# A change to a kernel

A Trainium2 kernel in Tile. Each change is traced through the code before it is run; then its result is given, and at the end why.

## The inputs

From the reference program:

~~~python
D_MODEL = 1024
BATCH = 1
SEQ = 1024
DEPTH = 1
CHUNK = 64
N_BRANCH = 4
D_MIX = 512
LRU_BLOCKS = 8
LRU_BLOCK = D_MIX // LRU_BLOCKS
LRU_CONV = 4
LRU_C = 8.0
SCONV_WIDTH = 3
RWKV_HEAD = 64
RWKV_HEADS = D_MIX // RWKV_HEAD
DECAY_LORA = 64
ICLR_LORA = 64
GATE_LORA = 128
GN_EPS = RWKV_HEAD * 1e-5
ATT_HEAD = 64
ATT_HEADS = D_MIX // ATT_HEAD
LEFT_CHUNKS = 8
BAND = (LEFT_CHUNKS + 1) * CHUNK
REL_CLIP = 128
NEG_INF = -1e30
D_FF = 4 * D_MODEL
D_PLE = 256
ALPHA = (2 * DEPTH) ** 0.25
BETA = (8 * DEPTH) ** -0.25
LN_EPS = 1e-5
COLS_A = 2 * D_MIX
COLS_B = 3 * D_MIX
COLS_C = 3 * D_MIX + DECAY_LORA + ICLR_LORA + GATE_LORA
COLS_D = 3 * D_MIX
IN_COLS = COLS_A + COLS_B + COLS_C + COLS_D
IN_SPLITS = (COLS_A, COLS_A + COLS_B, COLS_A + COLS_B + COLS_C)
RWKV_SPLITS = (D_MIX, 2 * D_MIX, 3 * D_MIX, 3 * D_MIX + DECAY_LORA, 3 * D_MIX + DECAY_LORA + ICLR_LORA)
kernel_name = 'hybrid_gated_streaming_encoder'
_first_inputs = setup_inputs
~~~

The reference program's inputs, by name, type and shape:

~~~text
x: float32 [1, 1024, 1024]
p: float32 [1, 1, 1024, 256]
w_in: float32 [1, 1024, 5888]
lru_conv_w: float32 [1, 4, 512]
lru_conv_b: float32 [1, 512]
lru_wr: float32 [1, 8, 64, 64]
lru_br: float32 [1, 512]
lru_wi: float32 [1, 8, 64, 64]
lru_bi: float32 [1, 512]
lru_lambda: float32 [1, 512]
sconv_w: float32 [1, 3, 512]
rwkv_mu: float32 [1, 1792]
rwkv_w0: float32 [1, 512]
rwkv_w2: float32 [1, 64, 512]
rwkv_a0: float32 [1, 512]
rwkv_a2: float32 [1, 64, 512]
rwkv_g2: float32 [1, 128, 512]
rwkv_k_k: float32 [1, 512]
rwkv_k_a: float32 [1, 512]
rwkv_r_k: float32 [1, 8, 64]
rwkv_gn_g: float32 [1, 512]
rwkv_gn_b: float32 [1, 512]
rel_bias: float32 [8, 257]
w_branch: float32 [1, 4, 512, 1024]
w_gate: float32 [1, 4, 1024, 1024]
b_gate: float32 [1, 4, 1024]
w_out: float32 [1, 1024, 1024]
ln1_g: float32 [1, 1024]
ln1_b: float32 [1, 1024]
w_ff1: float32 [1, 1024, 4096]
w_ff2: float32 [1, 4096, 1024]
w_ple: float32 [1, 256, 1024]
w_ple_gate: float32 [1, 1024, 1024]
b_ple_gate: float32 [1, 1024]
ln2_g: float32 [1, 1024]
ln2_b: float32 [1, 1024]
~~~

## The kernel

This version passes the check below. Parts that the changes do not touch are left out, as marked.

~~~python
import math
from contextlib import ExitStack
import numpy as np
import concourse.bass as bass
import concourse.tile as tile
from concourse import mybir
from concourse._compat import with_exitstack
F32 = mybir.dt.float32
F32R = mybir.dt.float32r
AF = mybir.ActivationFunctionType
ALU = mybir.AluOpType
AX = mybir.AxisListType
PSUM = bass.MemoryType.PSUM
DRAM = bass.MemoryType.DRAM
EH = 0.5 * math.exp(-0.5)
GN_EPS = 64e-5
LN_EPS = 1e-5
ALPHA = 2 ** 0.25
SQ2PI = math.sqrt(2.0 / math.pi)
def consts_np():
    P = 128
    i = np.arange(P)
    r, c = i[:, None], i[None, :]
    c64 = c[:, :64]
    strict, incl = (r % 64) < c64, (r % 64) <= c64
    lv = [(((r // (2 * z)) == (c // (2 * z))) & ((r // z) == (c // z) + 1))[:, (np.arange(P) // z) % 2 == 0] for z in (1, 2, 4, 8, 16, 32)]
    ones = (r // 64) == (c // 64)
    d1 = np.zeros((P, 260))
    d1[:, ::65] = 1
    return np.concatenate([np.eye(P), strict, incl] + lv + [ones, d1], 1).astype(np.float32)
C_A, C_Q, C_LV = 0, 64, 128
C_ON = C_LV + 384
C_D1 = C_ON + 128
C_N = C_D1 + 260
PB = {"g": 2, "r0": 1, "r1": 1, "q": 2, "o": 1, "s": 1}
class Rwkv:
    PTAG = {"pt": "r", "py": "r", "p12": "r", "po": "o", "px": "s", "pss": "s", "pp": "s", "py2": "s"}
    BUFS = {t: 2 for t in ("ar", "bk", "bkT", "AA", "Qs", "TTf", "W", "SV", "bv", "D", "zt", "gn", "wm")}
    BUFS["gg"] = 3
    ALT = ("YT", "Y", "Yo")
    def __init__(s, nc, pool, psum, ident, cst, pv, zs, ys):
        s.nc, s.pool, s.psum, s.ident, s.cst, s.pv, s.zs, s.ys = nc, pool, psum, ident, cst, pv, zs, ys
    def col(s, name, j):
        return s.pv[:, PVI[name], j:j + 1]
    def setup(s, cpool):
        nc, pv = s.nc, s.pv
        s.dec = cpool.tile([128, 4, 65], F32, name="dec")
        s.inv = cpool.tile([128, 4, 65], F32, name="inv")
        nc.gpsimd.memset(s.dec, 0.0)
        nc.gpsimd.memset(s.inv, 0.0)
        s.P = [cpool.tile([128, 2, 128], F32, name=f"P{i}") for i in range(3)]
        s.idr = cpool.tile([128, 128], F32R, name="idr")
        nc.scalar.activation(s.idr, s.ident, AF.Copy)
        s.nh = cpool.tile([128, 4], F32, name="nh4")
        nc.gpsimd.memset(s.nh, -0.5)
        s.cb = cpool.tile([128, 2], F32, name="cb")
        nc.vector.memset(s.cb[:, 0:1], -EH)
        nc.vector.memset(s.cb[:, 1:2], EH)
        s.ka = cpool.tile([128, 2, 4], F32, name="ka")
        nc.vector.tensor_scalar(s.ka[:, 0, :], pv[:, PVI['k_a'], :], 0.5, None, op0=ALU.mult)
        nc.vector.tensor_scalar(s.ka[:, 1, :], pv[:, PVI['k_a'], :], -0.5, 1.0, op0=ALU.mult, op1=ALU.add)
    def start_half(s, hf):
        for t in s.P:
            s.nc.gpsimd.memset(t, 0.0)
        s.ip = 0
    def unit(s, hf, b):
        nc, cst, ident = s.nc, s.cst, s.ident
        V, A, G, T, SY = nc.vector, nc.scalar, nc.gpsimd, nc.tensor, nc.sync
        u = f"_{hf}_{b}"
        j0 = 2 * hf
        def ps(n, w=512):
            tag = s.PTAG.get(n, "q")
            if tag == "r":
                tag += str(b % 2)
            return s.psum.tile([128, w], F32, tag=tag, name=n + u, bufs=PB[tag])
        def st(n, shape, tag=None, dt=F32):
            tag = tag or n
            if tag in s.ALT:
                tag += str(b % 2)
            return s.pool.tile(shape, dt, tag="rw_" + tag, name=n + u, bufs=s.BUFS.get(tag, 1))
        def fl(x):
            return x.rearrange("p a b -> p (a b)")
        def heads(x):
            return x.rearrange("p (h n) -> p h n", h=4)
# ... lines 85 to 98 left out
        D = st("D", [128, 4, 65])
        I = st("I", [128, 4, 65])
# ... lines 101 to 104 left out
        V.tensor_tensor_scan(fl(D), fl(dec), d1, 0.0, op0=ALU.mult, op1=ALU.add)
        V.tensor_tensor_scan(fl(I), fl(inv), d1, 0.0, op0=ALU.mult, op1=ALU.add)
        def ch(x):
            return x.rearrange("p a (c n) -> p a c n", c=2)
        def pc(x):
            return x.rearrange("p (a c) n -> p a c n", c=2)
        kk = st("kk", [128, 2, 128])
# ... lines 112 to 118 left out
        rows = (slice(64, 128), slice(0, 64))
# ... lines 120 to 129 left out
        V.tensor_tensor(km, km, k, op=ALU.mult)
        b2 = st("b2", [128, 2, 128], "tmp")
        V.scalar_tensor_tensor(b2, ta, 1.0, kk, op0=ALU.add, op1=ALU.mult)
# ... lines 133 to 147 left out
        AA = st("AA", [128, 4, 2, 64])
        Qs = st("Qs", [128, 4, 2, 64])
        mQ = cst[:, None, None, C_Q:C_Q + 64].to_broadcast((128, 2, 2, 64))
        q2 = [ps("pq"), ps("pq")]
# ... lines 152 to 169 left out
        SV = st("SV", [128, 2, 256])
# ... lines 171 to 179 left out
        W = st("W", [128, 256])
        A.activation(W, pw, AF.Copy)
        YT = st("YT", [128, 4, 128], dt=F32R)
        V.tensor_tensor(YT, Af, cst[:, None, C_ON:C_ON + 128].to_broadcast((128, 4, 128)), op=ALU.mult)
        Y = st("Y", [128, 4, 128], dt=F32R)
        def transposed(dst, src, n):
            p = ps("pt")
            for h in range(4):
                T.transpose(p[:, h * 128:h * 128 + 128], src.bitcast(F32)[:, h, :], ident)
            A.activation(dst, heads(p), AF.Copy)
        transposed(Y, YT, 0)
        for li in range(6):
# ... lines 192 to 199 left out
            p1 = ps("py", 256)
# ... lines 201 to 203 left out
            YT = st("YT", [128, 4, 128], dt=F32R)
            transposed(YT, Y, 1 + li)
        Tn, TN = Y, YT
        pr = ps("py")
# ... lines 208 to 210 left out
        R = st("R", [128, 4, 128], dt=F32R)
        V.tensor_tensor(R, heads(pr), Tn.bitcast(F32), op=ALU.subtract)
# ... lines 213 to 216 left out
        V.tensor_tensor(TTf, heads(pcr), TN.bitcast(F32), op=ALU.add)
        X = st("X", [128, 256])
        po = ps("po", 256)
        for c in range(2):
# ... lines 221 to 223 left out
            PD = st("PD", [128, 2, 128])
# ... lines 225 to 234 left out
            pp = ps("pp", 256)
# ... lines 236 to 263 left out
        G.tensor_tensor(y, y, bv, op=ALU.add)
        G.tensor_tensor(y, y, gg, op=ALU.mult)
        SY.dma_start(s.ys[j0:j0 + 2, :, tok].rearrange("t p n -> p t n"), y)
        return mark.ins
PV = ['w0', 'a0', 'k_k', 'k_a', 'r_k', 'gn_g', 'gn_b', 'cw0', 'cw1', 'cw2', 'cw3', 'cb', 'br', 'bi', 'lam', 'sw0', 'sw1', 'sw2']
PVI = {n: i for i, n in enumerate(PV)}
W_A, W_B, W_C, W_D = 0, 8, 20, 34
HP = 3000
LAG = 2
NO = 5
NZ = 10
NB = 3
SK = 0
LO = 2
L0 = 3
N0 = 4
NOB = 6
DP = 2
PF = 4
NG = 14
NH = 8
NA = 1.6
class Gemm:
    def __init__(s, nc, wpool, psum):
        s.nc = nc
        s.wpool = wpool
        s.psum = psum
    def split(s, src, hi, lo):
        s.nc.scalar.activation(hi, src, AF.Copy)
        s.nc.vector.tensor_tensor(lo, src, hi.bitcast(F32), op=ALU.subtract)
    def load(s, dram, n, name, whole=False):
        r = []
        wf = s.wpool.tile([128, n], F32, tag="wf", name="wf" + name, padded_shape=[128, 1024], bufs=2)
        s.nc.sync.dma_start(wf, dram)
        for c in range(0, n, 512):
            wh = s.wpool.tile([128, 512], F32R, tag="wh", name=f"wh{name}{c}")
            wl = s.wpool.tile([128, 512], F32R, tag="wl", name=f"wl{name}{c}")
            s.split(wf[:, c:c + 512], wh, wl)
            r += [(wh[:, k:k + 128], wl[:, k:k + 128]) for k in range(0, 512, 128)] if not whole else [(wh, wl)]
        return r
    def acc(s, ps, terms, first=True, last=True):
        n = len(terms)
        mm = s.nc.tensor.matmul
        for i, (lh, ll, rh, rl) in enumerate(terms):
            mm(ps, lh, rh, start=first and i == 0, stop=False)
            mm(ps, lh, rl, start=False, stop=False)
            mm(ps, ll, rh, start=False, stop=last and i == n - 1)
@with_exitstack
def trunk(ctx, tc, xT, xn, pT, w_in, w_gate, w_branch, w_out, w_ff1, w_ff2, w_ple, w_pg,
          pvd, mud, bgd, lrud, lora, biasd, b256, rows, cstd, mskd, out):
    nc = tc.nc
    V, A, G, T, SY = nc.vector, nc.scalar, nc.gpsimd, nc.tensor, nc.sync
    cp = ctx.enter_context(tc.tile_pool(name="cp", bufs=1))
    dr = ctx.enter_context(tc.tile_pool(name="dr", bufs=1, space=DRAM))
    wp = ctx.enter_context(tc.tile_pool(name="wp", bufs=3))
    psum = ctx.enter_context(tc.tile_pool(name="psum", bufs=2, space=PSUM))
    bp = ctx.enter_context(tc.tile_pool(name="bp", bufs=1))
    tp = ctx.enter_context(tc.tile_pool(name="tp", bufs=4))
    gm = Gemm(nc, wp, psum)
    def tmp(name):
        return tp.tile([128, 512], F32, tag="tmp", name=name)
    def ps(tag, name, w=512):
        return psum.tile([128, w], F32, tag=tag, name=name, bufs=PB[tag])
    zs = dr.tile([2, 12, 128, 1024], F32, name="zs")
    zw = dr.tile([128, 1024], F32, name="zw")
    qkv = dr.tile([3, 4, 128, 1024], F32, name="qkv")
    gsd = dr.tile([32, 128, 1024], F32, name="gsd")
    ysd = [dr.tile([4, 128, 1024], F32, name=f"ys{n}") for n in range(4)]
    xs = []
    def gemm_x(w, name, tag="g"):
        w = gm.load(w, 1024, name)
        for h in range(2):
            p = ps(tag, f"g{name}{h}")
            sl = slice(h * 512, h * 512 + 512)
            gm.acc(p, [w[k] + (xs[k][0][:, sl], xs[k][1][:, sl]) for k in range(8)])
            yield h, sl, p
    def gate(g):
        for h, sl, p in gemm_x(w_gate[g // 8, g % 8], f"gt{g}"):
            t = tmp(f"tg{g}{h}")
            A.activation(t, p, AF.Tanh, scale=0.5, bias=hbg[:, g:g + 1])
            yield h, sl, t
    def spill(g):
        for h, sl, t in gate(g):
            SY.dma_start(gsd[g, :, sl], t)
            yield 1
    spilled = [g for g in range(16) if g % 8 >= 1 + g // 8 * SK][:NG]
    with tc.tile_pool(name="mx", bufs=1) as mx:
        def t4(name, w=1024):
            return mx.tile([128, w], F32, tag="t4", name=name, bufs=6, padded_shape=[128, 1028])
        wz = mx.tile([128, 512], mybir.dt.bfloat16, tag="rw_X", name="wz")
        V.memset(wz, 0.0)
        pz = ps("s", "pz")
        for _ in range(NZ):
            T.matmul(pz, wz[:, 0:128], wz, start=True, stop=True)
        wt = [wp.tile([128, 1024], F32, tag="wf", name=f"wfc{i}", bufs=2) for i in (12, 13)]
        wf0 = [[], []]
        def first(i, c):
            wf, kw = wt[i][:, c:c + 512], [dict(name=f"w{t}c{12 + i}{c}") for t in "hl"]
            SY.dma_start(wf, w_in[W_C + 12 + i][:, c:c + 512])
            if i and c:
                wh, wl = (mx.tile([128, 512], F32R, tag=f"rw_{t}0", **k) for t, k in zip(("YT", "Y"), kw))
            else:
                wh, wl = (wp.tile([128, 512], F32R, tag=t, **k) for t, k in zip(("wh", "wl"), kw))
            gm.split(wf, wh, wl)
            wf0[i] += [(wh[:, k:k + 128], wl[:, k:k + 128]) for k in range(0, 512, 128)]
        zp = [[ps(t, f"gc{12 + i}{h}") for h in range(2)] for i, t in enumerate("gq")]
        first(0, 0)
        for k in range(8):
            xf = t4(f"xf{k}")
            SY.dma_start(xf, xT[k])
            xh = bp.tile([128, 1024], F32R, tag=f"s1_{k}", name=f"xh{k}")
            xl = bp.tile([128, 1024], F32R, tag=f"s2_{k}", name=f"xl{k}")
# ... lines 376 to 383 left out
        ident = cp.tile([128, 128], F32, name="ident")
        SY.dma_start(ident, cstd[:, 0:128])
        hbg = cp.tile([128, 32], F32, name="hbg")
        SY.dma_start(hbg, bgd)
        V.tensor_scalar(hbg, hbg, 0.5, None, op0=ALU.mult)
        nh = cp.tile([128, 4], F32, name="nh")
        G.memset(nh, -0.5)
        cst = mx.tile([128, C_N], F32, name="cst")
        SY.dma_start(cst, cstd[:, 128:])
        pv = mx.tile([128, len(PV), 4], F32, name="pv")
        SY.dma_start(pv, pvd)
        mu = mx.tile([128, 2, 14], F32, name="mu")
        SY.dma_start(mu[:, 0, :], mud)
        V.tensor_scalar(mu[:, 1, :], mu[:, 0, :], -1.0, 1.0, op0=ALU.mult, op1=ALU.add)
        hb = mx.tile([128, 2, 4], F32, name="hb")
        V.tensor_scalar(hb, pv[:, 0:2, :], 0.5, None, op0=ALU.mult)
        R = Rwkv(nc, mx, psum, ident, cst, pv, zs, ysd[2])
        R.setup(mx)
        H = (slice(0, 512), slice(512, 1024))
        def shifted(x, n, sl):
            return x[:, sl.start + n:sl.stop + n]
# ... lines 405 to 422 left out
        def low_rank(d):
            def rw(tag, name, dt=F32R):
                return mx.tile([128, 512], dt, tag="rw_" + tag, name=name, bufs=R.BUFS[tag])
# ... lines 426 to 457 left out
        def qkv_tile(i, j):
            for h, sl, p in gemm_x(w_in[W_D + 4 * i + j], f"d{i}{j}"):
                t = tmp(f"dh{i}{j}{h}")
                A.activation(t, p, AF.Copy, scale=0.125 if i == 0 else 1.0)
                SY.dma_start(qkv[i, j, :, sl], t)
        def pvc(n, j):
            return pv[:, PVI[n], j:j + 1]
        lv = mx.tile([128, 12, 4], F32, name="lv")
# ... lines 466 to 483 left out
        def lru(j):
            wri = mx.tile([128, 2, 128], F32, tag="wri", name=f"wri{j}")
# ... lines 486 to 550 left out
        def chain(*gs):
            for g in gs:
                yield from g
        def zc(tiles):
            for i in tiles:
                zc_tile(i)
                yield 2
        def halves(hf):
            return [q + 2 * hf + p for q in (0, 4, 8) for p in range(2)]
# ... lines 560 to 565 left out
        def qkvs():
            for j in range(4):
                for i in range(3):
                    qkv_tile(i, j)
                    yield 2
        oth = chain(zc(halves(1)), qkvs(), *(g for j in range(4) for g in (lru(j), sconv(j))), *(spill(g) for g in spilled[:NG - NB]))
        left = [0.0]
        def run(it, n):
            left[0] += n
            while left[0] > 0:
                w = next(it, None)
                if w is None:
                    return
                left[0] -= w
        marks = []
        for hf in range(2):
            R.start_half(hf)
            for b in range(8):
                with tc.high_priority(HP):
                    marks.append(R.unit(hf, b))
                with ExitStack() as after:
                    if len(marks) > max(LAG, L0):
                        after.enter_context(tc.issue_after(marks[-1 - LAG]))
                    run(oth, NO if len(marks) > N0 else NOB)
        run(oth, 1000)
    with tc.tile_pool(name="lt", bufs=1) as lt, ExitStack() as es:
        def slot(kind, i, shape, dt, name):
            return pools[kind].tile(shape, dt, tag=f"{kind}_{i}", name=name)
        pools = {"s3": lt, "s4": lt}
        ap = es.enter_context(tc.tile_pool(name="ap", bufs=1))
        msk = ap.tile([128, 640], F32, name="msk")
        SY.dma_start(msk, mskd)
        b2 = ap.tile([128, 8], F32, name="b2")
        SY.dma_start(b2, b256.partition_broadcast(128))
        def half(name):
            return ap.tile([128, 512], F32, tag="qk", name=name, bufs=1)
        def head(hd):
            q2, kh, kl = (ap.tile([128, 1024], F32R, tag=t, name=f"{t}{hd}", bufs=2) for t in ("q2", "kh", "kl"))
            r = hd % 2 * 64
            for g in range(2):
                sl = slice(g * 512, g * 512 + 512)
                for i in range(2):
                    t = half(f"qk{i}{hd}{g}")
# ... lines 609 to 615 left out
            bt = ap.tile([128, 256], F32, tag="bt", name=f"bt{hd}", bufs=2)
# ... lines 617 to 619 left out
        def attention(j):
# ... lines 621 to 630 left out
            ot = slot("s3", 1, [128, 1024], F32, f"ot{j}")
            def products(p, i, lo, n):
                for kx in (kh, kl):
                    T.matmul(p[:, 0:n], q2[:, i * 128:i * 128 + 128], kx[:, lo:lo + n], start=kx is kh, stop=kx is kl)
            def scores(i, par):
# ... lines 636 to 639 left out
                S = ap.tile([128, 640], F32, tag="aS", name="S" + u, bufs=1 + DP)
                sm = ap.tile([128, 6], F32, tag="sm", name="sm" + u, bufs=4)
                p2 = ps(f"r{i % 2}", "p2" + u)
# ... lines 643 to 656 left out
            def values(i, par, S, sm, n, k0):
                u = f"{j}_{i}_{par}"
                PT = ap.tile([128, 640], F32, tag="PT", name="PT" + u, bufs=2)
# ... lines 660 to 684 left out
            def retire():
                args = pend.pop(0)
                values(*args)
                if args[1] == 1 and args[0] % 4 == 3:
                    finish(args[0] // 4)
# ... lines 690 to 701 left out
        def attentions():
            heads.append(head(0))
            for j in range(4):
                yield from attention(j)
        att = attentions()
        owed = [0.0]
        def attend(n):
            owed[0] += n * NA
            n = int(owed[0])
            owed[0] -= n
            with tc.high_priority(HP):
                for _ in range(n):
                    next(att, None)
        acc = {}
        mH, mL = {}, {}
        late = list(range(24, 24 + NH))
        def gated(n, j):
            if n * 8 + j in spilled + late:
                ts = [tmp(f"tl{n}{j}{h}") for h in range(2)]
                for h, t in enumerate(ts):
                    SY.dma_start(t, gsd[n * 8 + j, :, h * 512:h * 512 + 512])
                attend(1)
                return ts
            ts = [t for _, _, t in gate(n * 8 + j)]
            attend(3)
            return ts
        attend(0)
        for g in spilled[NG - NB:]:
            attend(2)
            for _ in spill(g):
                pass
        for n in range(4):
            if n == 3:
                for g in late:
                    attend(2)
                    for _ in spill(g):
                        pass
                attend(1000)
                es.close()
                pools["s5"] = es.enter_context(tc.tile_pool(name="l2", bufs=1))
            ysp = []
            gts = {0: gated(n, 0)}
            for k in range(4):
                if n == 3 and k == 3:
                    ysp.append(ylast)
                    continue
                yf = wp.tile([128, 1024], F32, tag="wf", name=f"yf{n}{k}", bufs=2)
                SY.dma_start(yf, ysd[n][k])
                yh = slot("s4", 2 * k, [128, 1024], F32R, f"yh{n}{k}")
                yl = slot("s4", 2 * k + 1, [128, 1024], F32R, f"yl{n}{k}")
                gm.split(yf, yh, yl)
                ysp.append((yh, yl))
            for j in range(8):
                if j < 7:
                    gts[j + 1] = gated(n, j + 1)
                gt = gts.pop(j)
                wb = gm.load(w_branch[n, j], 512, f"wb{n}{j}")
                jp, jo = j // 2, j % 2
                for h in range(2):
# ... lines 761 to 769 left out
                    if n < 3:
                        G.tensor_tensor(acc[jp, h][:, jo, :], acc[jp, h][:, jo, :], gt[h], op=ALU.add)
                        continue
                    V.tensor_tensor(gt[h], acc[jp, h][:, jo, :], gt[h], op=ALU.add)
                    if jo == 0:
                        mH[jp, h] = slot("s5", 2 * jp + h, [128, 2, 512], F32R, f"mH{jp}{h}")
                        mL[jp, h] = slot("s3", 2 * jp + h, [128, 2, 512], F32R, f"mL{jp}{h}")
                    gm.split(gt[h], mH[jp, h][:, jo, :], mL[jp, h][:, jo, :])
        def slab(w, k, name):
            wf = wp.tile([128, 1024], F32, tag="wf", name=f"{name}f{k}", bufs=2)
            SY.dma_start(wf, w)
            wh = bp.tile([128, 1024], F32R, tag=f"s1_{k}", name=f"{name}h{k}")
            wl = bp.tile([128, 1024], F32R, tag=f"s2_{k}", name=f"{name}l{k}")
            gm.split(wf, wh, wl)
            return wh, wl
        def row(i, s, name):
            t = slot("s3", 8 + s, [128, 1024], F32, name)
            SY.dma_start(t, rows[i:i + 1, :].partition_broadcast(128))
            return t
        PT3 = ["g", "r0", "o", "q", "g", "r1", "s", "q"]
        def norm(v, name, g, b, o, dst=None):
            st = pools["s5"].tile([128, 2, 6], F32, tag="st", name="st" + name, bufs=2)
            mv = pools["s5"].tile([128, 5], F32, tag="mv", name="mv" + name, bufs=2)
            for h in range(2):
                V.bn_stats(st[:, h, :], v[h])
            V.bn_aggr(mv[:, 0:2], st)
            V.tensor_scalar(mv[:, 2:3], mv[:, 1:2], LN_EPS, None, op0=ALU.add)
            G.tensor_tensor(mv[:, 3:4], mv[:, 2:3], nh[:, 0:1], op=ALU.pow)
            for h in range(2):
                V.scalar_tensor_tensor(v[h], v[h], mv[:, 0:1], g[:, h * 512:h * 512 + 512], op0=ALU.subtract, op1=ALU.mult)
            for h in range(2):
                sl = slice(h * 512, h * 512 + 512)
                V.scalar_tensor_tensor(o[:, sl], v[h], mv[:, 3:4], b[:, sl], op0=ALU.mult, op1=ALU.add)
                if dst is not None:
                    SY.dma_start(dst[:, sl], o[:, sl])
        wo = [slab(w_out[k], k, "wo") for k in range(8)]
        g1, b1 = row(0, 0, "g1"), row(1, 1, "b1")
        x1 = []
        xH, xL = {}, {}
        def x1_transposed(i):
            hh, cs = i // 4, slice((i % 4) * 128, (i % 4) * 128 + 128)
            for kq in range(2):
                p = ps("gq"[kq], f"tx{i}{kq}")
                for c in range(4):
                    k = kq * 4 + c
                    T.transpose(p[:, c * 128:c * 128 + 128], x1[i][:, k * 128:k * 128 + 128], ident)
                for kp in (2 * kq, 2 * kq + 1):
                    if i % 4 == 0:
                        xH[kp, hh] = slot("s5", 2 * kp + hh, [128, 2, 512], F32R, f"x1H{kp}{hh}")
                        xL[kp, hh] = slot("s3", 2 * kp + hh, [128, 2, 512], F32R, f"x1L{kp}{hh}")
                    pp = p[:, (kp % 2) * 256:(kp % 2) * 256 + 256].rearrange("p (a b) -> p a b", a=2)
                    A.activation(xH[kp, hh][:, :, cs], pp, AF.Copy)
                    V.tensor_tensor(xL[kp, hh][:, :, cs], pp, xH[kp, hh][:, :, cs].bitcast(F32), op=ALU.subtract)
        for i in range(8):
            hh, cs = i // 4, slice((i % 4) * 128, (i % 4) * 128 + 128)
            xr = []
            for h in range(2):
                p = ps(PT3[(2 * i + h) % 8], f"wo{i}{h}")
                sl = slice(h * 512, h * 512 + 512)
                t = tmp(f"xr{i}{h}")
                SY.dma_start(t, xn[i * 128:i * 128 + 128, sl])
                A.activation(t, t, AF.Copy, scale=ALPHA)
                gm.acc(p, [(mH[k // 2, hh][:, k % 2, cs], mL[k // 2, hh][:, k % 2, cs], wo[k][0][:, sl], wo[k][1][:, sl]) for k in range(8)])
                V.scalar_tensor_tensor(t, p, 0.5, t, op0=ALU.mult, op1=ALU.add)
                xr.append(t)
            x1t = slot("s4", i, [128, 1024], F32, f"x1_{i}")
            norm(xr, f"n1{i}", g1, b1, x1t)
            x1.append(x1t)
            for t in {4: (0,), 5: (1, 2), 6: (3,)}.get(i, ()):
                x1_transposed(t)
        for i in range(4, 8):
            x1_transposed(i)
        bpl = row(4, 0, "bpl")
        pi = [0]
        def pst(name):
            pi[0] += 1
            return ps(PT3[pi[0] % 8], name)
        def embedding(n, h):
            r = n % 2 * 4
            sl = slice(h * 512, h * 512 + 512)
            wpg = []
            for k in range(0, 8, 2):
                wf = wp.tile([128, 2, 512], F32, tag="wf", name=f"pgf{k}{h}", bufs=2)
                SY.dma_start(wf, w_pg[k:k + 2, :, sl].rearrange("k p n -> p k n"))
                for i in range(2):
                    kk = k + i
                    w = bp.tile([128, 2, 512], F32R, tag=f"s{1 + kk // 4}_{r + kk % 4}", name=f"pg{kk}{h}")
                    gm.split(wf[:, i, :], w[:, 0, :], w[:, 1, :])
                    wpg.append((w[:, 0, :], w[:, 1, :]))
            wf = wp.tile([128, 2, 512], F32, tag="wf", name=f"plf{h}", bufs=2)
            SY.dma_start(wf, w_ple[:, :, sl].rearrange("k p n -> p k n"))
            wpl = []
            for k in range(2):
                w = bp.tile([128, 2, 512], F32R, tag=f"s2_{(r + 4) % 8 + 2 + k}", name=f"plw{k}{h}")
                gm.split(wf[:, k, :], w[:, 0, :], w[:, 1, :])
                wpl.append((w[:, 0, :], w[:, 1, :]))
            for i in range(8):
                hh, cs = i // 4, slice((i % 4) * 128, (i % 4) * 128 + 128)
                pf = pools["s5"].tile([128, 2, 128], F32, tag="pf", name=f"pf{i}{h}", bufs=2)
                SY.dma_start(pf, pT[:, :, i * 128:i * 128 + 128].rearrange("k p n -> p k n"))
                ph = pools["s5"].tile([128, 2, 128], F32R, tag="ph", name=f"ph{i}{h}", bufs=2)
                pl = pools["s5"].tile([128, 2, 128], F32R, tag="pl", name=f"pl{i}{h}", bufs=2)
                gm.split(pf, ph, pl)
                p = pst(f"pg{i}{h}")
                gm.acc(p, [(xH[k // 2, hh][:, k % 2, cs], xL[k // 2, hh][:, k % 2, cs]) + wpg[k] for k in range(8)])
                t = tmp(f"pt{i}{h}")
                V.tensor_tensor(t, p, bpl[:, sl], op=ALU.add)
                A.activation(t, t, AF.Tanh, scale=0.5)
                V.tensor_scalar(t, t, 0.5, 0.5, op0=ALU.mult, op1=ALU.add)
                p2 = pst(f"pl{i}{h}")
                gm.acc(p2, [(ph[:, k, :], pl[:, k, :]) + wpl[k] for k in range(2)])
                V.tensor_tensor(t, t, p2, op=ALU.mult)
                G.tensor_tensor(x1[i][:, sl], x1[i][:, sl], t, op=ALU.add)
        def feed_forward(n, fs, first=False, last=False):
            act, w2 = [], []
            for q, f in enumerate(fs):
                r = (2 * n + q) % 4
                ah = bp.tile([128, 1024], F32R, tag=f"s1_{2 * r}", name=f"ah{f}")
                al = bp.tile([128, 1024], F32R, tag=f"s1_{2 * r + 1}", name=f"al{f}")
                w1 = gm.load(w_ff1[f], 1024, f"f1{f}")
                for h in range(2):
                    sl = slice(h * 512, h * 512 + 512)
                    p = pst(f"f1{f}{h}")
                    gm.acc(p, [w1[k] + (xH[k // 2, h][:, k % 2, :], xL[k // 2, h][:, k % 2, :]) for k in range(8)])
                    t = tmp(f"rl{f}{h}")
                    A.activation(t, p, AF.Relu)
                    G.tensor_tensor(t, t, t, op=ALU.mult)
                    gm.split(t, ah[:, sl], al[:, sl])
                act.append((ah, al))
            for q, f in enumerate(fs):
                r = (2 * n + q) % 4
                wf = wp.tile([128, 1024], F32, tag="wf", name=f"w2f{f}", bufs=2)
                SY.dma_start(wf, w_ff2[f])
                wh = bp.tile([128, 1024], F32R, tag=f"s2_{2 * r}", name=f"w2h{f}")
                wl = bp.tile([128, 1024], F32R, tag=f"s2_{2 * r + 1}", name=f"w2l{f}")
                gm.split(wf, wh, wl)
                w2.append((wh, wl))
            for i in range(8):
                ts_ = slice(i * 128, i * 128 + 128)
                for h in range(2):
                    sl = slice(h * 512, h * 512 + 512)
                    p = pst(f"f2{n}{i}{h}")
                    gm.acc(p, [(act[q][0][:, ts_], act[q][1][:, ts_], w2[q][0][:, sl], w2[q][1][:, sl]) for q in range(len(fs))])
                    if first:
                        V.scalar_tensor_tensor(x1[i][:, sl], x1[i][:, sl], ALPHA, p, op0=ALU.mult, op1=ALU.add)
                    else:
                        V.tensor_tensor(x1[i][:, sl], x1[i][:, sl], p, op=ALU.add)
                if last:
                    norm([x1[i][:, 0:512], x1[i][:, 512:1024]], f"n2{i}", g2, b2_, x1[i], out[i * 128:i * 128 + 128, :])
        feed_forward(0, [0, 1], first=True)
        embedding(1, 0)
        feed_forward(2, [2, 3])
        embedding(3, 1)
        g2, b2_ = row(2, 0, "g2"), row(3, 1, "b2r")
        for g in range(2, 14):
            feed_forward(g + 2, [2 * g, 2 * g + 1])
        feed_forward(16, [28, 29, 30, 31], last=True)
def _pack(i):
    f = lambda a: np.ascontiguousarray(a, dtype=a.dtype)
    g = {n: np.asarray(a) for n, a in i.items()}
    P = 128
    d = {}
    x = g['x'][0]
    d['xT'] = f(x.T).reshape(8, P, 1024)
    d['xn'] = f(x)
    d['pT'] = f(g['p'][0, 0].T).reshape(2, P, 1024)
    def cols(w, kt):
        n = w.shape[1] // P
        return f(w.reshape(kt, P, n, P).transpose(2, 1, 0, 3)).reshape(n, P, kt * P)
    d['w_in'] = cols(g['w_in'][0], 8)
    d['w_gate'] = np.stack([cols(g['w_gate'][0, n], 8) for n in range(4)])
    d['w_branch'] = np.stack([cols(g['w_branch'][0, n], 4) for n in range(4)])
    d['w_out'] = f(g['w_out'][0]).reshape(8, P, 1024)
    d['w_ff1'] = cols(g['w_ff1'][0], 8)
    d['w_ff2'] = f(g['w_ff2'][0]).reshape(32, P, 1024)
    d['w_ple'] = f(g['w_ple'][0]).reshape(2, P, 1024)
    d['w_pg'] = f(g['w_ple_gate'][0]).reshape(8, P, 1024)
    vec = lambda a: np.asarray(a).reshape(4, P).T
    cw, sw = g['lru_conv_w'][0], g['sconv_w'][0]
    vs = [g['rwkv_w0'][0], g['rwkv_a0'][0], g['rwkv_k_k'][0], g['rwkv_k_a'][0], g['rwkv_r_k'][0], g['rwkv_gn_g'][0], g['rwkv_gn_b'][0],
          cw[0], cw[1], cw[2], cw[3], g['lru_conv_b'][0], g['lru_br'][0], g['lru_bi'][0], g['lru_lambda'][0], sw[0], sw[1], sw[2]]
    d['pvd'] = f(np.stack([vec(v) for v in vs], 1))
    d['mud'] = f(g['rwkv_mu'][0].reshape(14, P).T)
    d['bgd'] = f(g['b_gate'][0].reshape(32, P).T)
    l = np.zeros((2, 4, P, P), np.float32)
    for t, w in enumerate((g['lru_wr'][0], g['lru_wi'][0])):
        for b in range(8):
            o = (b % 2) * 64
            l[t, b // 2, o:o + 64, o:o + 64] = w[b]
    d['lrud'] = l
    lo = np.zeros((3, P, 512), np.float32)
    lo[0] = np.concatenate([g['rwkv_w2'][0]] * 2)
    lo[1] = np.concatenate([g['rwkv_a2'][0]] * 2)
    lo[2] = g['rwkv_g2'][0]
    d['lora'] = lo
    q = np.arange(P)[:, None]
    s = np.arange(256)[None, :]
    d['biasd'] = f(g['rel_bias'][:, np.clip(P + q - s, -128, 128) + 128])
    d['b256'] = f(g['rel_bias'][:, 256])
    d['rows'] = np.stack([g['ln1_g'][0], g['ln1_b'][0], g['ln2_g'][0], g['ln2_b'][0], g['b_ple_gate'][0]])
    d['cstd'] = consts_np()
    m = np.zeros((P, 640), np.float32)
    m[64:, 0:64] = -1e30
    m[0:64, 384 + 192:640] = -1e30
    d['mskd'] = m
    return d
_ORDER = ['xT', 'xn', 'pT', 'w_in', 'w_gate', 'w_branch', 'w_out', 'w_ff1', 'w_ff2', 'w_ple', 'w_pg',
          'pvd', 'mud', 'bgd', 'lrud', 'lora', 'biasd', 'b256', 'rows', 'cstd', 'mskd']
def build(nc, arrays):
    args = [nc.dram_tensor(n, arrays[n].shape, mybir.dt.from_np(arrays[n].dtype), kind="ExternalInput").ap() for n in _ORDER]
    args.append(nc.dram_tensor("out", (1024, 1024), F32, kind="ExternalOutput").ap())
    with tile.TileContext(nc, schedule_with_timeline_sim=True) as tc:
        trunk(tc, *args)
def kernel(**inputs):
    import concourse.bacc as _bacc
    from concourse.bass_utils import run_bass_kernel_spmd as _run
    nc = _bacc.Bacc("TRN2", target_bir_lowering=False, num_devices=1)
    arrays = _pack(inputs)
    build(nc, arrays)
    r = _run(nc, [arrays], core_ids=[0])
    return r.results[0]["out"].reshape(1, 1024, 1024)
~~~

## The check

Each version is built for the chip and then run in the instruction-level simulator with its race detector on. The run must end, and the outputs must be finite and agree with the reference within bounds. A version can fail by a data race, a semaphore race, a deadlock, NaN or inf, wrong values, a read of memory that it has not written, or a refusal by the build. The simulator fills memory that was never written with NaN and refuses most reads of bytes that still belong to an earlier tile. Tile gives a tile its slot at its first write; tiles of one tag take their slots in the order in which the code first writes them, while other ready work may be reordered; a deadlock over slots is found when the kernel is built.

## Change 1, to the kernel above

~~~diff
--- before.py
+++ after.py
@@ -310,7 +310,7 @@
             mm(ps, ll, rh, start=False, stop=last and i == n - 1)
 @with_exitstack
 def trunk(ctx, tc, xT, xn, pT, w_in, w_gate, w_branch, w_out, w_ff1, w_ff2, w_ple, w_pg,
-          pvd, mud, bgd, lrud, lora, biasd, b256, rows, cstd, mskd, out):
+          pvd, mud, bgd, bpd, lrud, lora, biasd, b256, rows, cstd, mskd, out):
     nc = tc.nc
     V, A, G, T, SY = nc.vector, nc.scalar, nc.gpsimd, nc.tensor, nc.sync
     cp = ctx.enter_context(tc.tile_pool(name="cp", bufs=1))
@@ -328,6 +328,7 @@
     zw = dr.tile([128, 1024], F32, name="zw")
     qkv = dr.tile([3, 4, 128, 1024], F32, name="qkv")
     gsd = dr.tile([32, 128, 1024], F32, name="gsd")
+    actd = dr.tile([32, 128, 1024], F32, name="actd")
     ysd = [dr.tile([4, 128, 1024], F32, name=f"ys{n}") for n in range(4)]
     xs = []
     def gemm_x(w, name, tag="g"):
@@ -591,7 +592,7 @@
     with tc.tile_pool(name="lt", bufs=1) as lt, ExitStack() as es:
         def slot(kind, i, shape, dt, name):
             return pools[kind].tile(shape, dt, tag=f"{kind}_{i}", name=name)
-        pools = {"s3": lt, "s4": lt}
+        pools = {"s1": bp, "s2": bp, "s3": lt, "s4": lt}
         ap = es.enter_context(tc.tile_pool(name="ap", bufs=1))
         msk = ap.tile([128, 640], F32, name="msk")
         SY.dma_start(msk, mskd)
@@ -738,7 +739,7 @@
                         pass
                 attend(1000)
                 es.close()
-                pools["s5"] = es.enter_context(tc.tile_pool(name="l2", bufs=1))
+                pools["s5"] = pools["s6"] = es.enter_context(tc.tile_pool(name="l2", bufs=1))
             ysp = []
             gts = {0: gated(n, 0)}
             for k in range(4):
@@ -787,6 +788,10 @@
             SY.dma_start(t, rows[i:i + 1, :].partition_broadcast(128))
             return t
         PT3 = ["g", "r0", "o", "q", "g", "r1", "s", "q"]
+        pi = [0]
+        def pst(name):
+            pi[0] += 1
+            return ps(PT3[pi[0] % 8], name)
         def norm(v, name, g, b, o, dst=None):
             st = pools["s5"].tile([128, 2, 6], F32, tag="st", name="st" + name, bufs=2)
             mv = pools["s5"].tile([128, 5], F32, tag="mv", name="mv" + name, bufs=2)
@@ -804,8 +809,13 @@
                     SY.dma_start(dst[:, sl], o[:, sl])
         wo = [slab(w_out[k], k, "wo") for k in range(8)]
         g1, b1 = row(0, 0, "g1"), row(1, 1, "b1")
+        hbp = pools["s5"].tile([128, 8], F32, tag="hbp", name="hbp")
+        SY.dma_start(hbp, bpd)
+        V.tensor_scalar(hbp, hbp, 0.5, None, op0=ALU.mult)
         x1 = []
-        xH, xL = {}, {}
+        raw = {}
+        def rawslot(kp, hh):
+            return ("s6", kp) if hh == 0 else ("s5", 2 * kp)
         def x1_transposed(i):
             hh, cs = i // 4, slice((i % 4) * 128, (i % 4) * 128 + 128)
             for kq in range(2):
@@ -815,11 +825,16 @@
                     T.transpose(p[:, c * 128:c * 128 + 128], x1[i][:, k * 128:k * 128 + 128], ident)
                 for kp in (2 * kq, 2 * kq + 1):
                     if i % 4 == 0:
-                        xH[kp, hh] = slot("s5", 2 * kp + hh, [128, 2, 512], F32R, f"x1H{kp}{hh}")
-                        xL[kp, hh] = slot("s3", 2 * kp + hh, [128, 2, 512], F32R, f"x1L{kp}{hh}")
+                        raw[kp, hh] = slot(*rawslot(kp, hh), [128, 2, 512], F32, f"x1R{kp}{hh}")
                     pp = p[:, (kp % 2) * 256:(kp % 2) * 256 + 256].rearrange("p (a b) -> p a b", a=2)
-                    A.activation(xH[kp, hh][:, :, cs], pp, AF.Copy)
-                    V.tensor_tensor(xL[kp, hh][:, :, cs], pp, xH[kp, hh][:, :, cs].bitcast(F32), op=ALU.subtract)
+                    (A.activation if kp % 2 else V.tensor_scalar)(raw[kp, hh][:, :, cs], pp, *((AF.Copy,) if kp % 2 else (1.0, None, ALU.mult)))
+        XB = {}
+        def block(name, kt, src, tag):
+            hi = slot(*tag[0], [128, 2, 512], F32R, f"x{name}h{kt}")
+            lo = slot(*tag[1], [128, 2, 512], F32R, f"x{name}l{kt}")
+            for c in range(2):
+                gm.split(src[:, c, :], hi[:, c, :], lo[:, c, :])
+                XB[name, kt + c] = (hi[:, c, :], lo[:, c, :])
         for i in range(8):
             hh, cs = i // 4, slice((i % 4) * 128, (i % 4) * 128 + 128)
             xr = []
@@ -837,93 +852,176 @@
             x1.append(x1t)
             for t in {4: (0,), 5: (1, 2), 6: (3,)}.get(i, ()):
                 x1_transposed(t)
+            if i == 6:
+                for kp in range(2):
+                    block("11", 2 * kp, raw[kp, 0], (("s3", 4 * kp), ("s3", 4 * kp + 2)))
         for i in range(4, 8):
             x1_transposed(i)
-        bpl = row(4, 0, "bpl")
-        pi = [0]
-        def pst(name):
-            pi[0] += 1
-            return ps(PT3[pi[0] % 8], name)
-        def embedding(n, h):
-            r = n % 2 * 4
-            sl = slice(h * 512, h * 512 + 512)
-            wpg = []
-            for k in range(0, 8, 2):
-                wf = wp.tile([128, 2, 512], F32, tag="wf", name=f"pgf{k}{h}", bufs=2)
-                SY.dma_start(wf, w_pg[k:k + 2, :, sl].rearrange("k p n -> p k n"))
-                for i in range(2):
-                    kk = k + i
-                    w = bp.tile([128, 2, 512], F32R, tag=f"s{1 + kk // 4}_{r + kk % 4}", name=f"pg{kk}{h}")
-                    gm.split(wf[:, i, :], w[:, 0, :], w[:, 1, :])
-                    wpg.append((w[:, 0, :], w[:, 1, :]))
-            wf = wp.tile([128, 2, 512], F32, tag="wf", name=f"plf{h}", bufs=2)
-            SY.dma_start(wf, w_ple[:, :, sl].rearrange("k p n -> p k n"))
-            wpl = []
-            for k in range(2):
-                w = bp.tile([128, 2, 512], F32R, tag=f"s2_{(r + 4) % 8 + 2 + k}", name=f"plw{k}{h}")
-                gm.split(wf[:, k, :], w[:, 0, :], w[:, 1, :])
-                wpl.append((w[:, 0, :], w[:, 1, :]))
-            for i in range(8):
-                hh, cs = i // 4, slice((i % 4) * 128, (i % 4) * 128 + 128)
-                pf = pools["s5"].tile([128, 2, 128], F32, tag="pf", name=f"pf{i}{h}", bufs=2)
-                SY.dma_start(pf, pT[:, :, i * 128:i * 128 + 128].rearrange("k p n -> p k n"))
-                ph = pools["s5"].tile([128, 2, 128], F32R, tag="ph", name=f"ph{i}{h}", bufs=2)
-                pl = pools["s5"].tile([128, 2, 128], F32R, tag="pl", name=f"pl{i}{h}", bufs=2)
-                gm.split(pf, ph, pl)
-                p = pst(f"pg{i}{h}")
-                gm.acc(p, [(xH[k // 2, hh][:, k % 2, cs], xL[k // 2, hh][:, k % 2, cs]) + wpg[k] for k in range(8)])
-                t = tmp(f"pt{i}{h}")
-                V.tensor_tensor(t, p, bpl[:, sl], op=ALU.add)
-                A.activation(t, t, AF.Tanh, scale=0.5)
+        def places():
+            for k in range(8):
+                yield "s1", k
+                yield "s2", k
+            for k in range(4):
+                yield "s3", 2 * k + 1
+                yield "s5", 2 * k + 1
+        pl = places()
+        def two():
+            return next(pl), next(pl)
+        def combine():
+            for kp in range(2):
+                block("21", 2 * kp, raw[2 + kp, 0], two())
+            for kp in range(2):
+                for c in range(2):
+                    V.tensor_tensor(raw[kp, 0][:, c, :], raw[kp, 1][:, c, :], raw[kp, 0][:, c, :], op=ALU.subtract)
+            t2 = []
+            for kp in range(2):
+                t2.append(slot("s3", 8 + kp, [128, 2, 512], F32, f"xT2{kp}"))
+                for c in range(2):
+                    V.tensor_tensor(t2[kp][:, c, :], raw[2 + kp, 1][:, c, :], raw[kp, 0][:, c, :], op=ALU.subtract)
+                block("T2", 2 * kp, t2[kp], two())
+            for kp in range(2):
+                block("T1", 2 * kp, raw[kp, 0], two())
+            for kp in range(2):
+                for c in range(2):
+                    G.tensor_tensor(raw[kp, 1][:, c, :], raw[2 + kp, 1][:, c, :], raw[kp, 1][:, c, :], op=ALU.subtract)
+                block("T3", 2 * kp, raw[kp, 1], two())
+            for kp in range(2):
+                block("22", 2 * kp, raw[2 + kp, 1], two())
+            for kp in range(2):
+                for c in range(2):
+                    G.tensor_tensor(raw[2 + kp, 0][:, c, :], raw[2 + kp, 0][:, c, :], t2[kp][:, c, :], op=ALU.subtract)
+                block("T4", 2 * kp, raw[2 + kp, 0], two())
+        late_tags = [("s5", 0), ("s5", 2), ("s5", 4), ("s5", 6), ("s3", 8), ("s3", 9)]
+        nt = [0]
+        def htmp(name):
+            nt[0] += 1
+            n = nt[0] % 10
+            if n < 4:
+                return tmp(name)
+            return slot(*late_tags[n - 4], [128, 512], F32, name)
+        def seven(w0, w1, name, sink, tiles=htmp):
+            wf = []
+            for i, w in enumerate((w0, w1)):
+                t = wp.tile([128, 1024], F32, tag="wf", name=f"wf{name}{i}", bufs=2)
+                SY.dma_start(t, w)
+                wf.append(t)
+            a11, a12, a21, a22 = (t[:, h * 512:h * 512 + 512] for t in wf for h in range(2))
+            def product(src, n, p, x, first=True):
+                wh = wp.tile([128, 512], F32R, tag="wh", name=f"wh{name}{n}")
+                wl = wp.tile([128, 512], F32R, tag="wl", name=f"wl{name}{n}")
+                gm.split(src, wh, wl)
+                gm.acc(p, [(wh[:, k * 128:k * 128 + 128], wl[:, k * 128:k * 128 + 128]) + XB[x, k] for k in range(4)], first=first)
+            def total(n, u, v, op):
+                t = wp.tile([128, 512], F32, tag=f"S{n}", name=f"S{n}{name}", bufs=1)
+                G.tensor_tensor(t, u, v, op=op)
+                return t
+            a = pst(f"a{name}")
+            product(a11, 1, a, "11")
+            p1 = tiles(f"p1{name}")
+            A.activation(p1, a, AF.Copy)
+            c = pst(f"c{name}")
+            product(a12, 2, c, "21")
+            V.tensor_tensor(p1, c, p1, op=ALU.add)
+            sink(0, 0, p1, None)
+            yield
+            s1 = total(1, a21, a22, ALU.add)
+            s2 = total(2, s1, a11, ALU.subtract)
+            product(s2, 3, a, "T2", first=False)
+            u2 = tiles(f"u2{name}")
+            A.activation(u2, a, AF.Copy)
+            b = pst(f"b{name}")
+            product(s1, 4, b, "T1")
+            p5 = tiles(f"p5{name}")
+            A.activation(p5, b, AF.Copy)
+            s3, s4 = a21, a12
+            G.tensor_tensor(s3, a11, a21, op=ALU.subtract)
+            G.tensor_tensor(s4, a12, s2, op=ALU.subtract)
+            product(s3, 5, a, "T3", first=False)
+            V.tensor_tensor(p5, a, p5, op=ALU.add)
+            sink(1, 1, p5, None)
+            product(s4, 6, b, "22", first=False)
+            V.tensor_tensor(u2, b, u2, op=ALU.add)
+            sink(0, 1, u2, None)
+            product(a22, 7, a, "T4", first=False)
+            sink(1, 0, None, a)
+        def embedding(n):
+            def sink(i, j, t, p):
+                ct = 2 * n + i
+                sl = slice(j * 512, j * 512 + 512)
+                if t is None:
+                    t = tmp(f"pt{ct}{j}")
+                A.activation(t, t if p is None else p, AF.Tanh, scale=0.5, bias=hbp[:, ct:ct + 1])
                 V.tensor_scalar(t, t, 0.5, 0.5, op0=ALU.mult, op1=ALU.add)
-                p2 = pst(f"pl{i}{h}")
-                gm.acc(p2, [(ph[:, k, :], pl[:, k, :]) + wpl[k] for k in range(2)])
+                p2 = pst(f"pl{ct}{j}")
+                gm.acc(p2, [(plw[:, 0, k, i * 128:i * 128 + 128], plw[:, 1, k, i * 128:i * 128 + 128], pTh[k][:, sl], pTl[k][:, sl]) for k in range(2)])
                 V.tensor_tensor(t, t, p2, op=ALU.mult)
-                G.tensor_tensor(x1[i][:, sl], x1[i][:, sl], t, op=ALU.add)
-        def feed_forward(n, fs, first=False, last=False):
+                p3 = pst(f"pq{ct}{j}")
+                for q in range(4):
+                    T.transpose(p3[:, q * 128:q * 128 + 128], t[:, q * 128:q * 128 + 128], ident)
+                for q in range(4):
+                    xs_ = x1[4 * j + q][:, ct * 128:ct * 128 + 128]
+                    V.scalar_tensor_tensor(xs_, xs_, ALPHA, p3[:, q * 128:q * 128 + 128], op0=ALU.mult, op1=ALU.add)
+            wf = tmp(f"plf{n}").rearrange("p (k n) -> p k n", k=2)
+            SY.dma_start(wf, w_ple[:, :, n * 256:n * 256 + 256].rearrange("k p n -> p k n"))
+            plw = pools["s5"].tile([128, 2, 2, 256], F32R, tag="plw", name=f"plw{n}")
+            gm.split(wf, plw[:, 0], plw[:, 1])
+            yield from seven(w_pg[2 * n], w_pg[2 * n + 1], f"pg{n}", sink, tmp)
+        def run_all(it):
+            for _ in it:
+                pass
+        def feed1(n):
+            def sink(i, j, t, p):
+                if t is None:
+                    t = htmp(f"rl{n}{i}{j}")
+                A.activation(t, t if p is None else p, AF.Relu)
+                G.tensor_tensor(t, t, t, op=ALU.mult)
+                SY.dma_start(actd[2 * n + i, :, j * 512:j * 512 + 512], t)
+            yield from seven(w_ff1[2 * n], w_ff1[2 * n + 1], f"f1{n}", sink)
+        combine()
+        pTh, pTl = [], []
+        for k in range(2):
+            pf = slot("s6", 2 * k, [128, 1024], F32, f"pf{k}")
+            SY.dma_start(pf, pT[k])
+            pTh.append(slot("s6", 2 * k + 1, [128, 1024], F32R, f"ph{k}"))
+            pTl.append(slot("s5", 4 * k, [128, 1024], F32R, f"pl{k}"))
+            gm.split(pf, pTh[k], pTl[k])
+        es_ = [embedding(n) for n in range(4)]
+        fs_ = [feed1(n) for n in range(16)]
+        next(es_[0])
+        next(es_[1])
+        run_all(es_[0])
+        run_all(es_[1])
+        run_all(es_[2])
+        run_all(es_[3])
+        for f in fs_:
+            run_all(f)
+        free = [("s1", k) for k in range(8)] + [("s2", k) for k in range(8)] + [("s3", k) for k in range(8)] + [("s5", 2 * k + 1) for k in range(4)] + [("s6", k) for k in range(4)]
+        fi = [0]
+        def place(name):
+            fi[0] += 1
+            return slot(*free[fi[0] % len(free)], [128, 1024], F32R, name)
+        def feed2(n, fs, last=False):
             act, w2 = [], []
-            for q, f in enumerate(fs):
-                r = (2 * n + q) % 4
-                ah = bp.tile([128, 1024], F32R, tag=f"s1_{2 * r}", name=f"ah{f}")
-                al = bp.tile([128, 1024], F32R, tag=f"s1_{2 * r + 1}", name=f"al{f}")
-                w1 = gm.load(w_ff1[f], 1024, f"f1{f}")
-                for h in range(2):
-                    sl = slice(h * 512, h * 512 + 512)
-                    p = pst(f"f1{f}{h}")
-                    gm.acc(p, [w1[k] + (xH[k // 2, h][:, k % 2, :], xL[k // 2, h][:, k % 2, :]) for k in range(8)])
-                    t = tmp(f"rl{f}{h}")
-                    A.activation(t, p, AF.Relu)
-                    G.tensor_tensor(t, t, t, op=ALU.mult)
-                    gm.split(t, ah[:, sl], al[:, sl])
-                act.append((ah, al))
-            for q, f in enumerate(fs):
-                r = (2 * n + q) % 4
-                wf = wp.tile([128, 1024], F32, tag="wf", name=f"w2f{f}", bufs=2)
-                SY.dma_start(wf, w_ff2[f])
-                wh = bp.tile([128, 1024], F32R, tag=f"s2_{2 * r}", name=f"w2h{f}")
-                wl = bp.tile([128, 1024], F32R, tag=f"s2_{2 * r + 1}", name=f"w2l{f}")
-                gm.split(wf, wh, wl)
-                w2.append((wh, wl))
+            for f in fs:
+                for src, dst, nm in ((actd[f], act, "a"), (w_ff2[f], w2, "w")):
+                    wf = wp.tile([128, 1024], F32, tag="wf", name=f"{nm}2f{f}", bufs=2)
+                    SY.dma_start(wf, src)
+                    hi, lo = place(f"{nm}2h{f}"), place(f"{nm}2l{f}")
+                    gm.split(wf, hi, lo)
+                    dst.append((hi, lo))
             for i in range(8):
                 ts_ = slice(i * 128, i * 128 + 128)
                 for h in range(2):
                     sl = slice(h * 512, h * 512 + 512)
                     p = pst(f"f2{n}{i}{h}")
                     gm.acc(p, [(act[q][0][:, ts_], act[q][1][:, ts_], w2[q][0][:, sl], w2[q][1][:, sl]) for q in range(len(fs))])
-                    if first:
-                        V.scalar_tensor_tensor(x1[i][:, sl], x1[i][:, sl], ALPHA, p, op0=ALU.mult, op1=ALU.add)
-                    else:
-                        V.tensor_tensor(x1[i][:, sl], x1[i][:, sl], p, op=ALU.add)
+                    V.tensor_tensor(x1[i][:, sl], x1[i][:, sl], p, op=ALU.add)
                 if last:
                     norm([x1[i][:, 0:512], x1[i][:, 512:1024]], f"n2{i}", g2, b2_, x1[i], out[i * 128:i * 128 + 128, :])
-        feed_forward(0, [0, 1], first=True)
-        embedding(1, 0)
-        feed_forward(2, [2, 3])
-        embedding(3, 1)
         g2, b2_ = row(2, 0, "g2"), row(3, 1, "b2r")
-        for g in range(2, 14):
-            feed_forward(g + 2, [2 * g, 2 * g + 1])
-        feed_forward(16, [28, 29, 30, 31], last=True)
+        groups = [[f, f + 1] for f in range(0, 28, 2)] + [[28, 29, 30, 31]]
+        for n, fs in enumerate(groups):
+            feed2(n, fs, last=n == len(groups) - 1)
 def _pack(i):
     f = lambda a: np.ascontiguousarray(a, dtype=a.dtype)
     g = {n: np.asarray(a) for n, a in i.items()}
@@ -943,7 +1041,7 @@
     d['w_ff1'] = cols(g['w_ff1'][0], 8)
     d['w_ff2'] = f(g['w_ff2'][0]).reshape(32, P, 1024)
     d['w_ple'] = f(g['w_ple'][0]).reshape(2, P, 1024)
-    d['w_pg'] = f(g['w_ple_gate'][0]).reshape(8, P, 1024)
+    d['w_pg'] = cols(g['w_ple_gate'][0], 8)
     vec = lambda a: np.asarray(a).reshape(4, P).T
     cw, sw = g['lru_conv_w'][0], g['sconv_w'][0]
     vs = [g['rwkv_w0'][0], g['rwkv_a0'][0], g['rwkv_k_k'][0], g['rwkv_k_a'][0], g['rwkv_r_k'][0], g['rwkv_gn_g'][0], g['rwkv_gn_b'][0],
@@ -951,6 +1049,7 @@
     d['pvd'] = f(np.stack([vec(v) for v in vs], 1))
     d['mud'] = f(g['rwkv_mu'][0].reshape(14, P).T)
     d['bgd'] = f(g['b_gate'][0].reshape(32, P).T)
+    d['bpd'] = f(g['b_ple_gate'][0].reshape(8, P).T)
     l = np.zeros((2, 4, P, P), np.float32)
     for t, w in enumerate((g['lru_wr'][0], g['lru_wi'][0])):
         for b in range(8):
@@ -966,7 +1065,7 @@
     s = np.arange(256)[None, :]
     d['biasd'] = f(g['rel_bias'][:, np.clip(P + q - s, -128, 128) + 128])
     d['b256'] = f(g['rel_bias'][:, 256])
-    d['rows'] = np.stack([g['ln1_g'][0], g['ln1_b'][0], g['ln2_g'][0], g['ln2_b'][0], g['b_ple_gate'][0]])
+    d['rows'] = np.stack([g['ln1_g'][0], g['ln1_b'][0], g['ln2_g'][0], g['ln2_b'][0]])
     d['cstd'] = consts_np()
     m = np.zeros((P, 640), np.float32)
     m[64:, 0:64] = -1e30
@@ -974,7 +1073,7 @@
     d['mskd'] = m
     return d
 _ORDER = ['xT', 'xn', 'pT', 'w_in', 'w_gate', 'w_branch', 'w_out', 'w_ff1', 'w_ff2', 'w_ple', 'w_pg',
-          'pvd', 'mud', 'bgd', 'lrud', 'lora', 'biasd', 'b256', 'rows', 'cstd', 'mskd']
+          'pvd', 'mud', 'bgd', 'bpd', 'lrud', 'lora', 'biasd', 'b256', 'rows', 'cstd', 'mskd']
 def build(nc, arrays):
     args = [nc.dram_tensor(n, arrays[n].shape, mybir.dt.from_np(arrays[n].dtype), kind="ExternalInput").ap() for n in _ORDER]
     args.append(nc.dram_tensor("out", (1024, 1024), F32, kind="ExternalOutput").ap())
@@ -983,7 +1082,7 @@
 def kernel(**inputs):
     import concourse.bacc as _bacc
     from concourse.bass_utils import run_bass_kernel_spmd as _run
-    nc = _bacc.Bacc("TRN2", target_bir_lowering=False, num_devices=1)
+    nc = _bacc.Bacc("TRN2", target_bir_lowering=False, num_devices=1, dynamic_dma_scratch_size=1024)
     arrays = _pack(inputs)
     build(nc, arrays)
     r = _run(nc, [arrays], core_ids=[0])
~~~

### Trace

1. The hunks in order:
   - `trunk` gains `bpd`; DRAM tile `actd` is added; `pools` gains "s1", "s2" (`bp`) and "s6" (`l2`).
   - `pi`/`pst` move ahead of `norm`, still over `PT3`; `hbp` (tag "hbp") is loaded and halved.
   - `x1_transposed` now writes fp32 `raw` tiles in s6_0..3 (half 0) and s5_0,2,4,6 (half 1). `block` splits into F32R pairs, with "11" made at `i == 6`.
   - `combine` forms 21, T2, T1, T3, 22 and T4 over `places()`.
   - `seven` is a generator of seven products, using wp tags wf (2), wh and wl (3), S1 and S2 (1), and PSUM tiles a, c, b.
   - `embedding` and `feed1` wrap `seven`. `feed2` reads `actd` back. A driver interleaves `es_[0]` and `es_[1]`.
   - `_pack` changes the `w_pg` layout, adds `bpd` and drops a row. The build sets a 1024-byte DMA scratch.

2. Is the seven-product algebra right? `combine` makes T1 = B12−B11, T2 = B22−T1, T3 = B22−B12, and "T4" = B21−T2. In `seven`: `a` = A11·B11, and C11 = a + A12·B21. `a` then gains S2·T2 (U2) and S3·T3 (U3). `b` = S1·T1, so C22 = U3 + P5. `b` gains S4·B22, so C12 = U2 + b. Last, `a` gains A22·(B21−T2), which is U3 − A22·(T2−B21) = C21. The signs agree.

3. Does `first=False` add correctly after an earlier `stop=True`? The Trainium skill says `last_mm` has no observable effect and the written bits stay set until the next `first_mm` in that bank. `a` keeps its bank while live, so on the chip the addition holds.

4. Are the block places available? "11" takes s3_0, 2, 4, 6 at `i == 6`. These were the half-0 `mL` tiles, last read by `i == 3`. `combine` uses 12 blocks × 2 = 24 places; `places()` yields 16 + 8 = 24. `raw[kp,1]` takes s5_2kp, the half-0 `mH`, also finished. `raw[kp,0]` is overwritten with T1 after block "11" has read it, an order Tile tracks. No fault here.

5. Does SBUF hold the late phase? Printed tags per partition:
   - cp 512+128+32 = 672; bp 16×4096 = 65536.
   - wp 8192+6144+6144+4096 = 24576; tp 8192.
   - lt (s3_0..9, s4_0..7) 73728.
   - l2 12×4096 + 4096 (`plw`) + about 224 for hbp, st and mv = 53472.

   The sum is 226176. Active bytes are 229376, less the 1024 scratch that the code names: 228352. It fits by about 2 KiB, as far as printed tags go. The tags for `acc` are in the omitted lines.

6. Operand rules. GpSimd's new `tensor_tensor` calls read wf, S, raw, `t2` and `t` tiles, all SBUF. VectorE's `a`+`p5`, `c`+`p1` and `b`+`u2` each have one PSUM input. `hbp` is [128, 8], written by DMA before `V.tensor_scalar`. `bpd` is (8,128).T, matching index `ct` = 2n+i ≤ 7. Nothing to object to.

7. Who owns which PSUM bank in the interleaved start? `PB` gives r0, r1, o, s one buffer each and g, q two. `pst` increments first, so its first call uses `PT3[1]`. No earlier code calls `pst`; the `wo` loop calls `ps` directly.
   - `next(es_[0])`: a = 1 → r0; c = 2 → o; sink(0,0) pl = 3 → q, pq = 4 → g; then `yield`.
   - `next(es_[1])`: a = 5 → r1; c = 6 → s; pl = 7 → q; pq = 8 → g.
   - `run_all(es_[0])` resumes: `product(s2, 3, a, "T2", first=False)` still writes a in r0. Then `b = pst(...)` is call 9, 9 % 8 = 1, so r0 again.

8. Can `b` get the r0 slot while `a` lives? r0 has one buffer, so `b`'s first matmul must wait until every access to es_[0]'s `a` is done. Those include `V.tensor_tensor(p5, a, p5, op=ALU.add)`. That add needs `p5` from `A.activation(p5, b, AF.Copy)`, and the copy needs product 4 into `b`. So b's first write waits for a's release, a's release waits for the add, and the add waits for b's product. Reordering cannot break a data dependence of this kind. This is a closed cycle.

9. Is that the only cycle? `wf` has `bufs=2`, and es_[0]'s two `wf` tiles are both still needed after the yield (a21, a22, a11, a12). es_[1]'s `wf` tiles therefore wait for es_[0] to finish. But es_[1]'s `wh` tiles for products 1 and 2 are first written ahead, in code order, of es_[0]'s `wh` for product 3, and they split from those `wf` tiles. es_[0]'s product 3 then waits on es_[1], whose weights wait on es_[0]: a second cycle, independent of PSUM.

10. `plw` has a single buffer too. es_[1]'s `plw` is written before es_[0]'s later sinks read theirs, so it waits for those sinks. es_[1]'s `pl` (call 7, tag q) needs that `plw`. es_[0]'s later q tile (its `pq`, call 11, 11 % 8 = 3) comes after call 7 in tag order. This closes a third cycle.

11. Do `feed1` and `feed2` add something different? Without interleaving, consecutive `a`, `c`, `b` calls take three successive PT3 entries, and one `feed1` makes no other `pst` call, so they do not share a single-buffer tag. `actd` is written in full (32 rows × two halves) before `feed2` reads it, through tracked DRAM tiles. These parts add no slot cycle, but come after the blocked embedding.

12. Weighing: values, operands and the printed space total hold. Three slot cycles arise in the driver's `next(es_[0])`, `next(es_[1])`, `run_all(es_[0])`. The r0 cycle is certain on every schedule, since it rests on data dependences and one buffer; the `wf`/`wh` cycle is equally firm under first-write order. A slot cycle is found when the kernel is built, before any value can be compared. The forecast is a deadlock at build.

Verdict before the run: it deadlocks (chance of passing: 3 in 100).

### Result

The version deadlocked.

~~~text
DeadlockException: Deadlock detected!
Tile wfpg10_14557 (needed by I-14558, InstDMACopy from kernel.py::906) is waiting for a slot of tag 'wf' of pool 'wp' (bufs=2); all of that tag's slots are held by wfpg00_14492, wfpg01_14494.
Tile plw1_14554 (needed by I-14555, InstActivation from kernel.py::292) is waiting for a slot of tag 'plw' of pool 'l2' (bufs=1); all of that tag's slots are held by plw0_14489.
If the tiles on a line above must be live at the same time, raise bufs= for their tag or give some of them another tag.
  line 1087, in kernel: build(nc, arrays)
  line 1080, in build: with tile.TileContext(nc, schedule_with_timeline_sim=True) as tc:
~~~

## Why change 1 failed

Another version passed the same check. Against the failing version (the hunks that bear on the fault; 4 others are left out):

~~~diff
--- before.py
+++ after.py
@@ -910,16 +910,17 @@
                 wh = wp.tile([128, 512], F32R, tag="wh", name=f"wh{name}{n}")
                 wl = wp.tile([128, 512], F32R, tag="wl", name=f"wl{name}{n}")
                 gm.split(src, wh, wl)
-                gm.acc(p, [(wh[:, k * 128:k * 128 + 128], wl[:, k * 128:k * 128 + 128]) + XB[x, k] for k in range(4)], first=first)
+                gm.acc(p, [(wh[:, k * 128:k * 128 + 128], wl[:, k * 128:k * 128 + 128]) + XB[x, k] for k in range(4)], first, skip_group_check=not first)
             def total(n, u, v, op):
                 t = wp.tile([128, 512], F32, tag=f"S{n}", name=f"S{n}{name}", bufs=1)
                 G.tensor_tensor(t, u, v, op=op)
                 return t
-            a = pst(f"a{name}")
+            ns[0] += 1
+            a = ps("g", f"a{name}")
             product(a11, 1, a, "11")
             p1 = tiles(f"p1{name}")
             A.activation(p1, a, AF.Copy)
-            c = pst(f"c{name}")
+            c = ps(f"r{ns[0] % 2}", f"c{name}")
             product(a12, 2, c, "21")
             V.tensor_tensor(p1, c, p1, op=ALU.add)
             sink(0, 0, p1, None)
@@ -929,7 +930,7 @@
             product(s2, 3, a, "T2", first=False)
             u2 = tiles(f"u2{name}")
             A.activation(u2, a, AF.Copy)
-            b = pst(f"b{name}")
+            b = ps("q", f"b{name}")
             product(s1, 4, b, "T1")
             p5 = tiles(f"p5{name}")
             A.activation(p5, b, AF.Copy)
@@ -987,13 +988,7 @@
             gm.split(pf, pTh[k], pTl[k])
         es_ = [embedding(n) for n in range(4)]
         fs_ = [feed1(n) for n in range(16)]
-        next(es_[0])
-        next(es_[1])
-        run_all(es_[0])
-        run_all(es_[1])
-        run_all(es_[2])
-        run_all(es_[3])
-        for f in fs_:
+        for f in es_ + fs_:
             run_all(f)
         free = [("s1", k) for k in range(8)] + [("s2", k) for k in range(8)] + [("s3", k) for k in range(8)] + [("s5", 2 * k + 1) for k in range(4)] + [("s6", k) for k in range(4)]
         fi = [0]
~~~

The message is caused by the driver lines `next(es_[0])`, `next(es_[1])`, `run_all(es_[0])`.

`seven` loads two "wf" tiles and yields after two products. The rest of es_[0] still reads `a21`, `a22`, `a11` and `a12`, so wfpg00 and wfpg01 keep both slots (`bufs=2`). `next(es_[1])` then asks for wfpg10, which waits.

es_[0] cannot go on and free them. The rule given with the check is that tiles of one tag are first written in code order. es_[1]'s `wh` tiles for products 1 and 2 come before es_[0]'s `wh` for product 3, and they are split from wfpg10. So product 3 waits for wfpg10, and wfpg10 waits for es_[0]'s later products.

`plw1` waits likewise: plw0 is the only slot (`bufs=1`) and es_[0]'s remaining sinks still read it.

The message names the two waits and their holders. The `wh` link is likely, read from the code.

`for f in es_ + fs_:` with `run_all(f)` cures it: each embedding finishes before the next begins. The passing version keeps the same "wf" and "plw" counts and the yield; serial running is what protects them. No check is silenced for this fault.

On a chip. The build stops while the instructions are being ordered, so no program exists and nothing reaches a chip.

The trace in hindsight. Step 9 decided it, and the message confirms its "wf" holders.

Step 10 reaches a real "plw" wait through a wrong link: "es_[0]'s later q tile (its `pq`, call 11" does not read `plw0`. A valid link is es_[0]'s `pl` at call 12 (12 % 8 = 4, tag g), behind es_[1]'s `pq` at call 8 (tag g), which needs `plw1`.

Step 8's r0 cycle follows from the code but is not in the message. The passing version lacks it: no interleaving, `a` in "g" and `b` in "q".

Step 3 left the check's view of `first=False` after a stop open; the failing build does not settle it. Step 5's total recounts to 226176.

To carry over. When generators that share pools are interleaved at a yield, list the tiles each holds across the yield against `bufs`, and check whether a tag's code-order first writes put the other generator's blocked tile ahead of the one that would free them.
